# A change to a kernel

A Trainium2 kernel in Tile for eight cores. Each change is traced through the code before it is run; then its result is given, and at the end why.

## The inputs

From the reference program:

~~~python
D_MODEL = 1024
BATCH = 1
SEQ = 512
DEPTH = 1
HEAD_DIM = 64
MIX_WIDTH = D_MODEL
FOX_WIDTH = MIX_WIDTH // 2
SB_WIDTH = MIX_WIDTH - FOX_WIDTH
N_FOX_HEADS = FOX_WIDTH // HEAD_DIM
N_SB_HEADS = SB_WIDTH // HEAD_DIM
IN_PROJ_WIDTH = 3 * FOX_WIDTH + 3 * SB_WIDTH + N_FOX_HEADS
Q_BLOCK = 128
N_MEM = 256
N_XATTN_HEADS = 4
XATTN_HEAD_DIM = D_MODEL // N_XATTN_HEADS
N_GROUPS = 4
EXPERTS_PER_GROUP = 4
N_EXPERTS = N_GROUPS * EXPERTS_PER_GROUP
TOP_K_IN_GROUP = 2
D_FF_EXPERT = D_MODEL // 4
EPS = 1e-6
kernel_name = "hymba_fox_stickbreak_hmoe_layer"
_drawn_inputs = setup_float32
def setup_float32(seed: int = 0) -> dict:
    key = jax.random.key(0)
    ks = jax.random.split(key, 24)
    f32 = jnp.float32
    nrm = lambda k, shape, scale: jax.random.normal(k, shape, f32) * scale
    gain = lambda k, shape: 1.0 + 0.02 * jax.random.normal(k, shape, f32)
    L = DEPTH
    return {
        "x": jax.random.normal(ks[0], (BATCH, SEQ, D_MODEL), f32),
        "mem": jax.random.normal(ks[1], (BATCH, N_MEM, D_MODEL), f32),
        "norm_mix": gain(ks[2], (L, D_MODEL)),
        "w_in": nrm(ks[3], (L, D_MODEL, IN_PROJ_WIDTH), D_MODEL ** -0.5),
        "b_forget": 3.0 + 0.5 * jax.random.normal(ks[4], (L, N_FOX_HEADS), f32),
        "norm_fox_out": gain(ks[5], (L, FOX_WIDTH)),
        "norm_sb_out": gain(ks[6], (L, SB_WIDTH)),
        "w_out": nrm(ks[7], (L, MIX_WIDTH, D_MODEL), MIX_WIDTH ** -0.5),
        "norm_xattn": gain(ks[8], (L, D_MODEL)),
        "norm_mem": gain(ks[9], (L, D_MODEL)),
        "w_xq": nrm(ks[10], (L, D_MODEL, D_MODEL), D_MODEL ** -0.5),
        "w_xkv": nrm(ks[11], (L, D_MODEL, 2 * D_MODEL), D_MODEL ** -0.5),
        "w_xo": nrm(ks[12], (L, D_MODEL, D_MODEL), D_MODEL ** -0.5),
        "norm_ffn": gain(ks[13], (L, D_MODEL)),
        "w_router_group": nrm(ks[14], (L, D_MODEL, N_GROUPS), D_MODEL ** -0.5),
        "b_router_group": nrm(ks[15], (L, N_GROUPS), 0.01),
        "w_router_expert": nrm(ks[16], (L, D_MODEL, N_EXPERTS), D_MODEL ** -0.5),
        "b_router_expert": nrm(ks[17], (L, N_EXPERTS), 0.01),
        "w_exp_gate": nrm(ks[18], (L, N_EXPERTS, D_MODEL, D_FF_EXPERT), D_MODEL ** -0.5),
        "w_exp_up": nrm(ks[19], (L, N_EXPERTS, D_MODEL, D_FF_EXPERT), D_MODEL ** -0.5),
        "w_exp_down": nrm(ks[20], (L, N_EXPERTS, D_FF_EXPERT, D_MODEL), D_FF_EXPERT ** -0.5),
        "norm_final": gain(ks[21], (D_MODEL,)),
    }
def setup_float32(seed=0):
    import zlib
    import numpy as np
    out = dict(_drawn_inputs(seed))
    spreads = {}
    factors = {'norm_fox_out': 3.122,
     'norm_sb_out': 3.081,
     'norm_xattn': 8.0,
     'norm_mem': 8.0,
     'norm_ffn': 2.87,
     'b_router_group': 64.0,
     'b_router_expert': 6.866,
     'norm_final': 7.56}
    for name, (base, spread) in spreads.items():
        noise = np.random.default_rng([zlib.crc32(name.encode()), seed]).standard_normal(out[name].shape)
        drawn = base * np.exp(spread * noise) if base else spread * noise
        out[name] = __import__('jax').numpy.asarray(drawn.astype(out[name].dtype))
    for name, factor in factors.items():
        out[name] = (out[name] * factor).astype(out[name].dtype)
    return out
def setup_inputs():
    return {k: jnp.asarray(v).astype(jnp.bfloat16) for k, v in setup_float32(0).items()}
~~~

## The kernel

This version passes the check below. Parts that the changes do not touch are left out, as marked.

~~~python
import contextlib
import numpy as np
import ml_dtypes
import concourse.bass as bass
import concourse.tile as tile
from concourse import mybir
BF = mybir.dt.bfloat16
H16 = mybir.dt.float16
F32 = mybir.dt.float32
FR = mybir.dt.float32r
ACT = mybir.ActivationFunctionType
ALU = mybir.AluOpType
AX = mybir.AxisListType
GROUPS = [list(range(8))]
ALL8 = ("core_a", "core_b", "hbm")
PAIRS = ("core_b", "hbm", "core_a")
EPS = 1e-6
NEG = -1e30
def input_shard_spec():
    return {
        "mem": (None, ALL8, None),
        "b_forget": (None, ALL8),
        "w_xo": (None, ("core_a", "core_b"), "hbm"),
        "w_exp_gate": (None, PAIRS, None, None),
        "w_exp_up": (None, PAIRS, None, None),
        "w_exp_down": (None, PAIRS, None, None),
    }
# ... lines 28 to 46 left out
    fold = (r // 2 == c // 2).astype(np.float32)
    return ident.astype(bf), ident.astype(np.float32), tb.astype(bf), tf.astype(np.float32), ts.astype(bf), fold
def kernel(tc, ins, outs):
    nc = tc.nc
    out = outs[0]
    V, S, T, P, Y = nc.vector, nc.scalar, nc.tensor, nc.gpsimd, nc.sync
    idb_d, idf_d, tb_d, tf_d, ts_d, fold_d = (nc.inline_tensor(a, name=n) for a, n in zip(
        _tables(), ("idb_const", "idf_const", "tb_const", "tf_const", "ts_const", "fold_const")))
    ET = mybir.EngineType
    es = contextlib.ExitStack()
    with es:
# ... lines 58 to 60 left out
        def sb(shape, dt, name, tag=None):
            return wp.tile(shape, dt, name=name, tag=tag or name)
        def cb_(shape, dt, name):
            return cp_.tile(shape, dt, name=name)
        def bank(name, shape=None, dt=F32):
            return ps.tile(shape or [128, 512], dt, name=name, tag="bank")
        @contextlib.contextmanager
        def collective(shared_outs, sems):
            with tc.collective(replica_groups=GROUPS, shared_outs=shared_outs, sems=sems) as cc:
                def send(dst, src, sem, repeat=None, rearrange=None):
                    if repeat:
                        inc = cc.remote_dma_broadcast_einops(dst, src, remote_sem=cc.sems[sem], repeat=repeat)
                    else:
                        inc = cc.remote_dma_broadcast_einops(dst, src, remote_sem=cc.sems[sem], rearrange=rearrange)
                    return lambda: cc.wait_inc(cc.sems[sem], inc, acquire=[dst])
                yield cc, send
        def mm(o, l, r, start, stop=True):
            T.matmul(o, lhsT=l, rhs=r, start=start, stop=stop, skip_group_check=True)
        epst = cb_([128, 1], F32, "epst")
        V.memset(epst[:], EPS)
        def rstd(dst, src, n, name):
            t = sb(list(dst.shape), F32, f"rstd_{name}")
            S.activation(t[:], src, ACT.Ln, scale=1.0 / n, bias=epst[0:dst.shape[0], :])
            S.activation(dst, t[:], ACT.Exp, scale=-0.5)
        LNEXP = "natural_log_exp_and_others"
        es.enter_context(tc.manual_schedule(engines={ET.PE, ET.Activation, ET.DVE, ET.SP}))
        mraw = cb_([32, 1024], BF, "mraw")
        Y.dma_start(out=mraw[:], in_=ins["mem"][0])
        xraw = sb([128, 4, 1024], BF, "xraw")
        for i in range(4):
            Y.dma_start(out=xraw[:, i, :], in_=ins["x"][0, i * 128:(i + 1) * 128, :])
        idb = cb_([128, 128], BF, "idb")
        S.dma_start(out=idb[:], in_=idb_d[:, :])
# ... lines 94 to 98 left out
        P.dma_start(out=idf[:], in_=idf_d[:, :])
        identF = idf[:]
        identR = idf[:].bitcast(FR)
        S.preload_act_table_set(LNEXP)
        pid = Y.partition_id()
        w_in = ins["w_in"][0].rearrange("(k p) n -> p k n", p=128)
        wraw = sb([128, 8, 385], BF, "wraw")
        for j, base in enumerate((512, 2048, 0, 1536)):
            Y.dma_start(out=wraw[:, :, j * 64:(j + 1) * 64], in_=w_in[:, :, bass.ds(pid * 64 + base, 64)])
        Y.dma_start(out=wraw[:, :, 384:385], in_=w_in[:, :, bass.ds(pid + 3072, 1)], allow_slow_non_contiguous=True)
        tb = cb_([128, 640], BF, "tb")
        Y.dma_start(out=tb[:], in_=tb_d[:, :])
        mask_qk, mask_kq, mask_sb, ones, blk = (tb[:, i * 128:(i + 1) * 128] for i in range(5))
        for j, base in enumerate((1024, 2560)):
            Y.dma_start(out=wraw[:, :, 256 + j * 64:320 + j * 64], in_=w_in[:, :, bass.ds(pid * 64 + base, 64)])
        w_xkv = ins["w_xkv"][0].rearrange("(k p) n -> p k n", p=128)
        wkv = cb_([128, 8, 384], BF, "wkv")
        Y.dma_start(out=wkv[:, :, 0:128], in_=w_xkv[:, :, bass.ds(pid * 128, 128)])
        tf = cb_([128, 640], F32, "tf")
        Y.dma_start(out=tf[:], in_=tf_d[:, :])
# ... lines 119 to 121 left out
        Y.dma_start(out=xown[:], in_=ins["x"][0, bass.ds(pid * 64, 64), :])
        Y.dma_start(out=wkv[:, :, 128:384], in_=w_xkv[:, :, bass.ds((pid // 2) * 256 + 1024, 256)])
        wxo = cb_([128, 2, 512], BF, "wxo")
        Y.dma_start(out=wxo[:], in_=ins["w_xo"][0].rearrange("(k p) n -> p k n", p=128))
        wout = cb_([128, 8, 1024], BF, "wout")
        Y.dma_start(out=wout[0:64, :, :], in_=ins["w_out"][0, 0:512, :].rearrange("(k p) n -> p k n", p=64))
        Y.dma_start(out=wout[64:128, :, :], in_=ins["w_out"][0, 512:1024, :].rearrange("(k p) n -> p k n", p=64))
# ... lines 129 to 131 left out
        P.dma_start(out=gstage[16:24, :], in_=ins["norm_final"].rearrange("(k p) -> k p", p=128))
        P.dma_start(out=gstage[24:32, 0:64], in_=ins["norm_fox_out"][0].rearrange("(k p) -> k p", p=64))
        P.dma_start(out=gstage[24:32, 64:128], in_=ins["norm_sb_out"][0].rearrange("(k p) -> k p", p=64))
        bfr = cb_([1, 1], BF, "bfr")
        P.dma_start(out=bfr[:], in_=ins["b_forget"][:, :])
# ... lines 137 to 143 left out
        ssx = sb([128, 4], F32, "ssx")
        ssm = sb([32, 1], F32, "ssm")
        rsm = sb([32, 1], F32, "rsm")
        ms = sb([32, 1024], F32, "ms")
        qxz = sb([128, 8, 128], H16, "qxz")
        wz = cb_([128, 512], BF, "wz")
# ... lines 150 to 153 left out
        kb32 = sb([128, 512], F32, "kb")
        V.memset(kk32[64:128, :], 0.0)
        V.memset(kb32[0:64, :], 0.0)
        kk, kb_ = kk32[:].bitcast(FR), kb32[:].bitcast(FR)
        V.memset(zrow[:], 0.0)
        V.tensor_tensor_reduce(msq[:], mraw[:], mraw[:], 1.0, 0.0, ALU.mult, ALU.add, ssm[:])
        rstd(rsm[:], ssm[:], 1024, "m")
        def keep_warm(n):
            warm = bank("warm")
            for _ in range(n):
                mm(warm[:], wz[:, 0:128], wz[:], True)
        keep_warm(9)
        g0p = bank("g0p", [128, 16], BF)
        T.transpose(g0p[:], gst0[:], ident[0:16, 0:16])
        g_mm = cb_([128, 16], F32, "g_mm")
        V.memset(va[:], 1.0)
        V.memset(vb[:], 0.0)
        V.tensor_scalar(ms[:], mraw[:], rsm[:], None, op0=ALU.mult)
        V.tensor_copy(g_mm[:], g0p[:])
        g_mix, g_mem = g_mm[:, 0:8], g_mm[:, 8:16]
        S.activation(junk[:], xraw[:, 0, :], ACT.Square, accum_out=ssx[:, 0:1])
        S.activation(junk[:], xraw[:, 1, :], ACT.Square, accum_out=ssx[:, 1:2])
        S.activation(junk[:], xraw[:, 3, :], ACT.Square, accum_out=ssx[:, 3:4])
        uT = sb([128, 8, 512], FR, "uT", "big16")
        tps = [bank(f"tp{b}", [128, 2, 512], BF) for b in range(4)]
        def x_transposes(i):
            for k in range(8):
                T.transpose(tps[k // 2][:, k % 2, i * 128:(i + 1) * 128], xraw[:, i, k * 128:(k + 1) * 128], ident)
        x_transposes(0)
        x_transposes(1)
        mtp = bank("mtp", [128, 8, 32])
        for k in range(8):
            T.transpose(mtp[:, k, :], ms[:, k * 128:(k + 1) * 128], identF[0:32, 0:32])
        x_transposes(2)
        x_transposes(3)
        keep_warm(3)
        V.tensor_tensor_reduce(junk2[:], xraw[:, 2, :], xraw[:, 2, :], 1.0, 0.0, ALU.mult, ALU.add, ssx[:, 2:3])
        rsx = sb([128, 4], F32, "rsx")
        rsxh = sb([128, 2, 4], BF, "rsxh")
        def evict(k):
            S.activation(uT[:, k, :], tps[k // 2][:, k % 2, :], ACT.Copy, scale=g_mix[:, k:k + 1])
            V.tensor_scalar(uT[:, 4 + k, :], tps[2 + k // 2][:, k % 2, :], g_mix[:, 4 + k:5 + k], None, op0=ALU.mult)
        evict(0)
        rstd(rsx[:], ssx[:], 1024, "x")
        evict(1)
        V.tensor_copy(rsxh[:, 0], rsx[:])
# ... lines 200 to 202 left out
        m32 = sb([128, 8, 32], F32, "m32")
        V.tensor_tensor(m32[:], mtp[:], g_mem.unsqueeze(2).to_broadcast([128, 8, 32]), op=ALU.mult)
        wf = sb([128, 8, 385], FR, "wf", "w12")
        for j in range(4):
            P.tensor_copy(wf[:, :, j * 64:(j + 1) * 64], wraw[:, :, j * 64:(j + 1) * 64])
        P.tensor_copy(wf[:, :, 384:385], wraw[:, :, 384:385])
        P.tensor_copy(wf[:, :, 256:384], wraw[:, :, 256:384])
        mhl = sb([128, 8, 2, 32], H16, "mhl")
        P.tensor_copy(mhl[:, :, 0, :], m32[:])
        P.tensor_tensor(mhl[:, :, 1, :], m32[:], mhl[:, :, 0, :], op=ALU.subtract)
        mnT = sb([128, 8, 8, 2, 32], H16, "mnT", "t8a")
        mnTv = mnT[:].rearrange("p r k h t -> p r (k h t)")
        with collective([mnTv], 1) as (cc, send):
            send(mnTv, mhl[:].rearrange("p k h t -> p (k h t)"), 0, repeat="R p f -> S p R f")()
        KO = (0, 4, 1, 5, 2, 6, 3, 7)
        def proj(p, c0, c1, n0=0, n1=8):
            for n_ in range(n0, n1):
                k = KO[n_]
                mm(p, wf[:, k, c0:c1], uT[:, k, :], n_ == 0, n_ == 7)
# ... lines 222 to 227 left out
        for t in range(2):
            for i in range(4):
                mm(rsp[:, i * 128:(i + 1) * 128], rsxh[:, t, i:i + 1].to_broadcast([128, 128]), ident, t == 0 and i == 0)
        proj(pk[:], 0, 128, 4, 8)
        proj(pq[:], 128, 256)
        rsb = sb([128, 512], F32, "rsb")
        S.copy(rsb[:], rsp[:])
        S.preload_act_table(ACT.Softplus)
        V.scalar_tensor_tensor(kb_[64:128, :], pk[64:128, :], 0.125, rsb[64:128, :], ALU.mult, ALU.mult)
        V.scalar_tensor_tensor(kk[0:64, :], pk[0:64, :], 0.125, rsb[0:64, :], ALU.mult, ALU.mult)
        bneg = sb([1, 1], F32, "bneg")
        V.tensor_scalar(bneg[:], bfr[:], -1.0, None, op0=ALU.mult)
        V.tensor_tensor(qq[:], pq[:], rsb[:], op=ALU.mult)
        pf_ = bank("pf_", [1, 512])
# ... lines 242 to 256 left out
        for kb in (3, 1, 2):
            S.activation(spv[kb], zt[kb], ACT.Softplus)
        S.preload_act_table_set(LNEXP)
        s1a, s1b, s1c = bank("s1a"), bank("s1b"), bank("s1c")
        s1 = [s1b[:, 384:512], s1c[:, 0:256], s1b[:, 0:384], s1a[:, 0:512]]
        SO = (3, 1, 2, 0)
# ... lines 263 to 265 left out
        for i in SO:
            mm(s1[i][:, i * 128:(i + 1) * 128], ident, mask_qk, False)
        Kf = sb([128, 8, 2, 256], H16, "Kf", "xraw")
        og = sb([128, 8, 64], F32, "og")
        VWf = sb([128, 8, 2, 512], H16, "VWf", "big16")
        Kfv = Kf[:].rearrange("p r h f -> p r (h f)")
        VWfv = VWf[:].rearrange("p r h f -> p r (h f)")
        col_b = collective([Kfv, og[:], VWfv], 3)
        cc, send = col_b.__enter__()
# ... lines 275 to 292 left out
        def load_wxq(k0, k1):
            Y.dma_start(out=wxq[:, k0:k1], in_=ins["w_xq"][0, k0 * 128:k1 * 128].rearrange("(k p) n -> p k n", p=128))
# ... lines 295 to 306 left out
        pf = sb([128, 1280], FR, "pf")
        pfv = [pf[:, off[i]:off[i] + 512 - 128 * i] for i in range(4)]
        s2 = [bank("s2") for _ in range(4)]
        def fox_p(kb):
            n = 512 - 128 * kb
            mm(s2[kb][:, 0:n], kk[:, kb * 128:(kb + 1) * 128], qq[:, kb * 128:512], True)
            mm(s2[kb][:, 0:128], ident, mask_kq, False)
            for i in range(kb, 4):
                mm(s2[kb][:, (i - kb) * 128:(i - kb + 1) * 128], nm[:, i:i + 1].to_broadcast([128, 128]), ident, False)
            S.activation(pfv[kb], s2[kb][:, 0:n], ACT.Exp, bias=cc_[:, kb:kb + 1])
# ... lines 317 to 339 left out
        for cs in halves:
            S.activation(rden[:, cs], rden[:, cs], ACT.Exp, scale=-1.0)
            V.tensor_tensor(oTf[0:64, cs], po[0:64, cs], rden[:, cs], op=ALU.mult)
        wait_o = send(og[:], oT[:], 1, rearrange="R p S t -> S p R t")
        wait_o()
        hb = [bank("ha", [128, 4, 64]), bank("hb", [128, 4, 64])]
        def hc(c):
            return hb[c // 4][:, c % 4, :]
# ... lines 348 to 350 left out
        G = cb_([128, 32], F32, "G")
# ... lines 352 to 366 left out
        V.tensor_tensor(khl[:, 1, :], pkm[:], khl[:, 0, :], op=ALU.subtract)
        wait_k = send(Kfv, khl[:].rearrange("p h f -> p (h f)"), 0, repeat="R p f -> S p R f")
        pvt = bank("pvt", [128, 2, 256])
        def pvt_mm(d):
            for k in range(8):
                mm(pvt[:, d, :], wkv[:, k, 128 + d * 128:256 + d * 128], mnT[:, :, k, 0, :], d == 0 and k == 0)
# ... lines 373 to 387 left out
        for j in range(2):
# ... lines 389 to 391 left out
            S.copy(vw[:, j, :], pvw[:])
        wait_v = send(VWfv, vw[:].rearrange("p h f -> p (h f)"), 2, repeat="R p f -> S p R f")
        wait_v()
        col_b.__exit__(None, None, None)
# ... lines 396 to 408 left out
        Y.dma_start(out=wr[:, :, 0:4], in_=ins["w_router_group"][0].rearrange("(k p) n -> p k n", p=128), allow_slow_non_contiguous=True)
        Y.dma_start(out=wr[:, :, 4:20], in_=ins["w_router_expert"][0].rearrange("(k p) n -> p k n", p=128), allow_slow_non_contiguous=True)
        Y.dma_start(out=rb[:, 0:4], in_=ins["b_router_group"][:, :].to_broadcast([64, 4]))
        Y.dma_start(out=rb[:, 4:20], in_=ins["b_router_expert"][:, :].to_broadcast([64, 16]))
        ts = cb_([64, 128], BF, "ts")
        upto, slotno = ts[:, 0:64], ts[:, 64:128]
        Y.dma_start(out=ts[:], in_=ts_d[:, :])
        fold = sb([128, 128], F32, "fold", "junk2")
        Y.dma_start(out=fold[:], in_=fold_d[:, :])
        gfb_ = sb([128, 512], BF, "gfb", "junk")
# ... lines 419 to 421 left out
        def load_gu(e):
            Y.dma_start(out=wg[:, e], in_=ins["w_exp_gate"][0, e].rearrange("(k p) n -> p k n", p=128))
            Y.dma_start(out=wu[:, e], in_=ins["w_exp_up"][0, e].rearrange("(k p) n -> p k n", p=128))
        load_gu(0)
        def out_mm(a):
            for c in range(8):
                for k in range(8):
                    mm(hc(c), wout[:, k, c * 128:(c + 1) * 128], a[:, k, :], False)
# ... lines 430 to 435 left out
        for b in range(2):
# ... lines 437 to 439 left out
            V.tensor_tensor(hx32[:, sl, :], hb[b][:], gxb, op=ALU.mult)
            S.activation(sq2[:, sl, :], hb[b][:], ACT.Square)
            V.tensor_tensor(hxl[:, sl, :], hx32[:, sl, :], hxh[:, sl, :], op=ALU.subtract)
        pxq = [bank("pxqa", [128, 4, 64]), bank("pxqb", [128, 4, 64])]
        def xq(half, a, k0, k1, first=False):
            for c in range(4):
                for k in range(k0, k1):
                    cc = 4 * half + c
                    mm(pxq[half][:, c, :], wxq[:, k, cc * 128:(cc + 1) * 128], a[:, k, :], first and c == 0 and k == 0)
        xq(0, hxh, 0, 4, True)
        xq(1, hxh, 0, 4, True)
# ... lines 451 to 457 left out
        rsx2 = sb([128, 64], F32, "rsx2")
        rstd(rsx2[:], pss2[:], 1024, "2")
        rsx3 = sb([128, 64], F32, "rsx3")
        V.tensor_scalar(rsx3[:], rsx2[:], 0.0625, None, op0=ALU.mult)
        V.tensor_copy(wg[0:1, 1, 0, 0:1], rsx3[0:1, 0:1])
        load_gu(1)
        qx32 = sb([128, 8, 64], F32, "qx32", "qx32")
        qxl = sb([128, 8, 64], H16, "qxl")
        rs3b = rsx3[:].unsqueeze(1).to_broadcast([128, 4, 64])
        pl = bank("pl", [128, 2, 256])
        plt = [bank("plt0", [128, 2, 2, 64]), bank("plt1", [128, 2, 2, 64])]
        started = [False, False]
        for hf in range(2):
            sl = slice(4 * hf, 4 * hf + 4)
            qz = qxz[:, sl, hf * 64:hf * 64 + 64]
            V.tensor_tensor(qz, pxq[hf][:], rs3b, op=ALU.mult)
            V.tensor_tensor(qx32[:, sl, :], pxq[hf][:], rs3b, op=ALU.mult)
            V.tensor_tensor(qxl[:, sl, :], qx32[:, sl, :], qz, op=ALU.subtract)
            for par in range(2):
                for d in range(2):
                    c = 2 * (2 * hf + par) + d
                    mm(pl[:, par, :], qxz[:, c, :], Kf[:, c, 0, :], hf == 0 and par == 0 and d == 0)
        for hf in range(2):
            for kt, lo in ((0, 0), (1, 0), (0, 1)):
                for par in range(2):
                    for j in range(2):
                        for d in range(2):
                            c = 2 * (2 * hf + par) + d
                            q_ = qxl[:, c, :] if lo else qxz[:, c, hf * 64:hf * 64 + 64]
                            mm(plt[par][:, j, hf, :], Kf[:, c, kt, j * 128:(j + 1) * 128], q_, not started[par])
                            started[par] = True
        xmx = sb([128, 2], F32, "xmx")
        V.tensor_reduce(xmx[:], pl[:], axis=AX.X, op=ALU.max)
        xnm = sb([128, 2], BF, "xnm")
        V.tensor_scalar(xnm[:], xmx[:], -1.0, None, op0=ALU.mult)
        wrf = sb([128, 8, 20], F32, "wrf")
        V.tensor_copy(wrf[:], wr[:])
# ... lines 495 to 497 left out
        for par in range(2):
            for j in range(2):
                mm(plt[par][:, j].rearrange("p a b -> p (a b)"), xnm[:, par:par + 1].to_broadcast([128, 128]), ident, False)
            S.activation(pxt[:, par], plt[par][:].rearrange("p j a b -> p j (a b)"), ACT.Exp)
        pxd = [bank("pxd0", [128, 128]), bank("pxd1", [128, 128])]
        for par in range(2):
# ... lines 504 to 506 left out
            S.activation(rxd[:, par], rxd[:, par], ACT.Exp, scale=-1.0)
            V.tensor_tensor(pxn[:, par], pxt[:, par], rxd[:, par].unsqueeze(1).to_broadcast([128, 2, 128]), op=ALU.mult)
        keep_warm(2)
        def vw_mm(par, half):
            for c in range(4 * half, 4 * half + 4):
                for hf in range(2):
                    for j in range(2):
                        mm(hc(c), VWf[:, 2 * (2 * hf + par) + half, j, (c % 4) * 128:(c % 4) * 128 + 128],
                           pxn[:, par, j, hf * 64:hf * 64 + 64], False)
        vw_mm(0, 0)
        vw_mm(0, 1)
        vw_mm(1, 0)
        vw_mm(1, 1)
        CAP = 32
        ug = sb([128, 2, 8, 4, CAP], BF, "ug", "w12")
        gtall = sb([128, 8, 2 * CAP + 2], BF, "gtall", "pf")
        yrecv = sb([128, 4, 8, 2, CAP], BF, "yrecv", "t8a")
        usend = sb([128, 2, 2, 4, 4, CAP], BF, "usend", "big16")
        gsend = sb([128, 2, 4, 2 * CAP + 2], BF, "gsend")
        ysend = sb([128, 4, 8, 2, CAP], BF, "ysend", "xraw")
        sgall = sb([128, 4, 8 * CAP], BF, "sgall", "spz")
        hidall = sb([128, 4, 8, CAP], BF, "hidall", "pz")
        ysm = sb([128, 8, 128], BF, "ysm", "t1")
        ofg = sb([128, 8, 512], BF, "ofg", "wxq")
        rsg = sb([128, 8], F32, "rsg")
        def moe_outs(yr):
            return [ug[:].rearrange("p h r k t -> p (h r k t)"), gtall[:].rearrange("p r f -> p (r f)"),
                    yr[:].rearrange("p q r c t -> p (q r c t)")]
        col_c = collective(moe_outs(yrecv), 7)
        _, send = col_c.__enter__()
        h3g = sb([128, 8, 64], F32, "h3g", "vb")
        h3 = sb([128, 4, 64, 2], F32, "h3", "va")
        sq3 = sb([128, 8, 64], BF, "sq3")
        for b in range(2):
            sl = slice(4 * b, 4 * b + 4)
            V.tensor_tensor(h3g[:, sl, :], hb[b][:], g_ffn[:, sl].unsqueeze(2).to_broadcast([128, 4, 64]), op=ALU.mult)
            S.activation(sq3[:, sl, :], hb[b][:], ACT.Square)
        V.tensor_copy(wd[0:1, 0, 0, 0:1], h3g[0:1, 4, 0:1])
        for e in range(2):
# ... lines 546 to 553 left out
        for k in range(8):
            T.transpose(ptok[k // 4][:, (k % 4) * 128:(k % 4) * 128 + 128], h3g[:, k, :], identF)
        for b in range(2):
            S.copy(h3[:, :, :, b], hb[b][:])
        rs3 = sb([64, 1], F32, "rs3")
        rstd(rs3[:], prt[:, 20:21], 1024, "3")
        lg = sb([64, 20], F32, "lg")
        V.scalar_tensor_tensor(lg[:], prt[:, 0:20], rs3[:], rb[:], ALU.mult, ALU.add)
        utok = sb([64, 1024], BF, "utok", "kb")
        S.mul(utok[:, 0:512], ptok[0][:], rs3[:])
        S.mul(utok[:, 512:1024], ptok[1][:], rs3[:])
        gm = sb([64, 1], F32, "gm")
        V.tensor_reduce(gm[:], lg[:, 0:4], axis=AX.X, op=ALU.max)
        ingr = sb([64, 4], BF, "ingr")
        V.tensor_scalar(ingr[:], lg[:, 0:4], gm[:], None, op0=ALU.is_ge)
        outgr = sb([64, 4], BF, "outgr")
        V.tensor_scalar(outgr[:], lg[:, 0:4], gm[:], 512.0, op0=ALU.is_lt, op1=ALU.mult)
# ... lines 571 to 573 left out
        mm(pos[0:64, 0:4], ident[0:64, 0:64], outgr[:], False)
        htok = [bank("htok0", [128, 256]), bank("htok1", [128, 256])]
        def residual(c):
            mm(htok[c // 2][:, (c % 2) * 128:(c % 2) * 128 + 128], h3[:, c].rearrange("p a b -> p (a b)"), identF, c % 2 == 0)
        residual(0)
        residual(1)
        sel = sb([64, 2, 4, CAP], BF, "sel")
        def select(t, src):
            V.tensor_tensor(sel[:, t], slotno[:, t * CAP:(t + 1) * CAP].unsqueeze(1).to_broadcast([64, 4, CAP]),
                            src.unsqueeze(2).to_broadcast([64, 4, CAP]), op=ALU.is_equal)
            return sel[:, t].rearrange("p g s -> p (g s)")
        sel0 = select(0, pos[0:64, 0:4])
        cm = sb([128, 1], F32, "cm")
        V.tensor_reduce(cm[:], pos[:, 4:8], axis=AX.X, op=ALU.max)
        posm = sb([64, 4], F32, "posm")
        V.tensor_copy(posm[:], pos[0:64, 0:4])
        def gather(sl, send):
            for h in range(2):
                for m in range(2):
                    gu = bank("gu", [128, 4, 4, CAP])
                    for k in range(4):
                        mm(gu[:, k].rearrange("p g s -> p (g s)"), utok[:, (4 * h + k) * 128:(4 * h + k) * 128 + 128], sl, k == 0)
                    (V.tensor_copy if m else S.copy)(usend[:, h, m].rearrange("p g k s -> p k g s"), gu[:])
                send(ug[:, h].rearrange("p r k t -> p r (k t)"), usend[:, h].rearrange("p m g k s -> p (m g) (k s)"), h,
                     rearrange="R p S f -> S p R f")()
        gather(sel0, send)
        residual(2)
        residual(3)
        P.tensor_copy(gsend[:, :, :, 2 * CAP:2 * CAP + 2].rearrange("p m g x -> p (m g) x"),
                      cm[:].unsqueeze(2).to_broadcast([128, 8, 2]))
        gmn = sb([64, 1], F32, "gmn")
        V.tensor_scalar(gmn[:], gm[:], -1.0, None, op0=ALU.mult)
        ge = sb([64, 4], F32, "ge")
        gs = sb([64, 1], F32, "gs")
        S.activation(ge[:], lg[:, 0:4], ACT.Exp, bias=gmn[:], accum_out=gs[:])
        gpen = sb([64, 4], F32, "gpen")
        V.tensor_scalar(gpen[:], lg[:, 0:4], gm[:], NEG, op0=ALU.is_lt, op1=ALU.mult)
        el = sb([64, 16], F32, "el")
        V.tensor_tensor(el[:].rearrange("p (g e) -> p g e", g=4), lg[:, 4:20].rearrange("p (g e) -> p g e", g=4),
                        gpen[:].unsqueeze(2).to_broadcast([64, 4, 4]), op=ALU.add)
        t8 = sb([64, 8], F32, "t8")
        V.max(t8[:], el[:])
        n1 = sb([64, 1], F32, "n1")
        V.tensor_scalar(n1[:], t8[:, 0:1], -1.0, None, op0=ALU.mult)
        ee = sb([64, 16], F32, "ee")
        S.activation(ee[:], el[:], ACT.Exp, bias=n1[:])
        e2 = sb([64, 1], F32, "e2")
        S.activation(e2[:], t8[:, 1:2], ACT.Exp, bias=n1[:])
        S.preload_act_table(ACT.Silu)
        den = sb([64, 1], F32, "den")
        V.tensor_scalar(den[:], e2[:], 1.0, gs[:], op0=ALU.add, op1=ALU.mult)
        rdn = sb([64, 1], F32, "rdn")
        V.reciprocal(rdn[:], den[:])
        em = sb([64, 16], F32, "em")
        V.tensor_scalar(em[:], el[:], t8[:, 1:2], rdn[:], op0=ALU.is_ge, op1=ALU.mult)
        eg = sb([64, 16], F32, "eg")
        V.tensor_tensor(eg[:], em[:], ee[:], op=ALU.mult)
        gi = sb([64, 4], F32, "gi")
        V.tensor_reduce(gi[:], eg[:].rearrange("p (g e) -> p e g", g=4), axis=AX.X, op=ALU.add)
        gib = sb([64, 4], BF, "gib")
        V.tensor_copy(gib[:], gi[:])
        def gates(sl, send):
            pg_ = bank("pg_", [128, 2, 2, 4, CAP])
            for x in range(4):
                mm(pg_[:, x // 2, x % 2].rearrange("p g s -> p (g s)"), gib[:, x:x + 1].to_broadcast([64, 128]), sl, x == 0)
            for m in range(2):
                V.tensor_copy(gsend[:, m, :, 0:2 * CAP].rearrange("p g (e s) -> p e g s", e=2), pg_[:, m])
            send(gtall[:], gsend[:].rearrange("p m g f -> p (m g) f"), 2, rearrange="R p S f -> S p R f")()
        def sel_spread(t):
            sx = sb([64, 2, 4, 2, CAP], BF, "selx")
            V.memset(sx[:], 0.0)
            for a in range(2):
                V.tensor_copy(sx[:, a, :, a], sel[:, t])
            return sx
        def sel_tokens(sx, name):
            pst = bank("pst", [128, 2, 2, 64], BF)
            for a in range(2):
                for gp in range(2):
                    T.transpose(pst[:, gp, a], sx[:, a, 2 * gp:2 * gp + 2].rearrange("p g a s -> p (g a s)"), ident[0:64, 0:64])
            st = sb([128, 2, 128], BF, name)
            V.tensor_copy(st[:].rearrange("p g (t a) -> p g a t", a=2), pst[:])
            return st
        def ffn_mm(p, w, e, f, h):
            for k in range(4):
                mm(p[:], w[:, e, 4 * h + k, f * 128:(f + 1) * 128], ug[:, h, :, k, :], h == 0 and k == 0, h == 1 and k == 3)
        def silu(e, f, pg):
            sg = sgall[:, 2 * e + f, :].rearrange("p (r s) -> p r s", r=8)
            S.activation(sg, pg[:], ACT.Silu)
        def gated(e, f, pu):
            i = 2 * e + f
            sg = sgall[:, i, :].rearrange("p (r s) -> p r s", r=8)
            V.tensor_tensor(sg, sg, gtall[:, :, e * CAP:(e + 1) * CAP], op=ALU.mult)
            V.tensor_tensor(hidall[:, i], pu[:], sg, op=ALU.mult)
        def ffn(e, f):
            pg, pu = bank("pg", [128, 8, CAP]), bank("pu", [128, 8, CAP])
            for p, w in ((pg, wg), (pu, wu)):
                for h in range(2):
                    ffn_mm(p, w, e, f, h)
                if w is wg:
                    silu(e, f, pg)
            gated(e, f, pu)
        def down(q0, n, yr, send):
            pys = [[bank("py", [128, 8, CAP]) for _ in range(2)] for _ in range(n)]
            for i0, i1 in ((0, 3), (3, 4)):
                for j in range(n):
                    q = q0 + j
                    for a in range(2):
                        c = q + 4 * a
                        for i in range(i0, i1):
                            mm(pys[j][a][:], wd[:, i // 2, i % 2, c * 128:(c + 1) * 128], hidall[:, i], i == 0, i == 3)
                    if i1 == 4:
                        S.copy(ysend[:, q, :, 0], pys[j][0][:])
                        V.tensor_copy(ysend[:, q, :, 1], pys[j][1][:])
                        send(yr[:, q].rearrange("p r c t -> p r (c t)"), ysend[:, q].rearrange("p r c t -> p r (c t)"), 3 + q,
                             rearrange="R p S f -> S p R f")()
        def slots(q, yr):
            yp = bank("yp", [128, 2, 128])
            for gp in range(2):
                for m in range(2):
                    r = 4 * m + 2 * gp
                    mm(yp[:, gp], yr[:, q, r:r + 2].rearrange("p r c t -> p (r c t)"), ident, gp == 0 and m == 0)
            (S.copy if q == 3 else V.tensor_copy)(ysm[:, 2 * q:2 * q + 2], yp[:])
        def scatter(q, st):
            for a in range(2):
                mm(htok[q // 2][:, (q % 2) * 128:(q % 2) * 128 + 128], st[:, a], ysm[:, 2 * q + a], False)
        first = [[bank("pg", [128, 8, CAP]), bank("pu", [128, 8, CAP])] for _ in range(2)]
        for f in range(2):
            for p, w in zip(first[f], (wg, wu)):
                ffn_mm(p, w, 0, f, 0)
        gates(sel0, send)
        sx0 = sel_spread(0)
        for f in range(2):
            for p, w in zip(first[f], (wg, wu)):
                ffn_mm(p, w, 0, f, 1)
                if w is wg:
                    silu(0, f, p)
        for f in range(2):
            gated(0, f, first[f][1])
        selT0 = sel_tokens(sx0, "selT0")
        for f in range(2):
            ffn(1, f)
        fl = sb([1, 1], F32, "fl")
        fli = sb([1, 1], mybir.dt.int32, "fli")
        V.tensor_reduce(fl[:], gtall[0:1, :, 2 * CAP], axis=AX.X, op=ALU.max)
        V.tensor_copy(fli[:], fl[:])
        down(0, 2, yrecv, send)
        down(2, 1, yrecv, send)
        down(3, 1, yrecv, send)
        col_c.__exit__(None, None, None)
        longest = nc.values_load(fli[0:1, 0:1], min_val=0, max_val=64)
        with tc.If(longest > CAP):
            yrecv2 = sb([128, 4, 8, 2, CAP], BF, "yrecv2", "wraw")
            sel1 = select(1, posm[:])
            with collective(moe_outs(yrecv2), 7) as (_, send2):
                gather(sel1, send2)
                gates(sel1, send2)
                selT1 = sel_tokens(sel_spread(1), "selT1")
                for e in range(2):
                    for f in range(2):
                        ffn(e, f)
                for q in range(4):
                    down(q, 1, yrecv2, send2)
                for q in range(4):
                    slots(q, yrecv2)
                    scatter(q, selT1)
        S.preload_act_table_set(LNEXP)
        ofu = sb([128, 512], BF, "ofu", "rden")
        ofv = [ofg[:, :, q * 128:(q + 1) * 128] for q in range(4)]
        sqf = sb([128, 512], BF, "sqf")
        ssf = sb([128, 4], F32, "ssf")
        pf1 = bank("pf1", [128, 1])
        with tc.collective(replica_groups=GROUPS, shared_outs=[ofg[:].rearrange("p r d -> p (r d)"), rsg[:]], sems=1) as cc:
            incs = []
            for q in range(4):
                slots(q, yrecv)
            for b in range(2):
                for q in (2 * b, 2 * b + 1):
                    scatter(q, selT0)
                cb = slice(b * 256, b * 256 + 256)
                V.tensor_tensor(ofu[:, cb], htok[b][:], gfb_[:, cb], op=ALU.mult)
                for q in (2 * b, 2 * b + 1):
                    incs.append(cc.remote_dma_broadcast_einops(ofv[q], ofu[:, q * 128:(q + 1) * 128], remote_sem=cc.sems[0], repeat="R p f -> S p R f"))
                S.activation(sqf[:, cb], htok[b][:], ACT.Square, accum_out=ssf[:, b:b + 1])
            for b in range(2):
                mm(pf1[:], fold[:], ssf[:, b:b + 1], b == 0, b == 1)
            rsf = sb([128, 1], F32, "rsf")
            rstd(rsf[:], pf1[:], 1024, "f")
            incs.append(cc.remote_dma_broadcast_einops(rsg[:].unsqueeze(2), rsf[:], remote_sem=cc.sems[0], repeat="R p f -> S p R f"))
            cc.wait_inc(cc.sems[0], sum(incs), acquire=[rsg[:], ofg[:].rearrange("p r d -> p (r d)")])
            outv = out[0].rearrange("(r p) (h d) -> (p h) r d", p=64, h=2)
            for r in range(8):
                if r in (3, 7):
                    S.mul(ofg[:, r, :], ofg[:, r, :], rsg[:, r:r + 1])
                else:
                    V.tensor_scalar(ofg[:, r, :], ofg[:, r, :], rsg[:, r:r + 1], None, op0=ALU.mult)
                if r % 2:
                    Y.dma_start(out=outv[:, r - 1:r + 1, :], in_=ofg[:, r - 1:r + 1, :])
~~~

## The check

Each version is built for the chip and then run in the instruction-level simulator with its race detector on. The run must end, and the outputs must be finite and agree with the reference within bounds. A version can fail by a data race, a semaphore race, a deadlock, NaN or inf, wrong values, a read of memory that it has not written, or a refusal by the build. The simulator fills memory that was never written with NaN and refuses most reads of bytes that still belong to an earlier tile. Tile gives a tile its slot at its first write; tiles of one tag take their slots in the order in which the code first writes them, while other ready work may be reordered; a deadlock over slots is found when the kernel is built.

## Change 1, to the kernel above

~~~diff
--- before.py
+++ after.py
@@ -157,7 +157,6 @@
         kk, kb_ = kk32[:].bitcast(FR), kb32[:].bitcast(FR)
         V.memset(zrow[:], 0.0)
         V.tensor_tensor_reduce(msq[:], mraw[:], mraw[:], 1.0, 0.0, ALU.mult, ALU.add, ssm[:])
-        rstd(rsm[:], ssm[:], 1024, "m")
         def keep_warm(n):
             warm = bank("warm")
             for _ in range(n):
@@ -168,11 +167,11 @@
         g_mm = cb_([128, 16], F32, "g_mm")
         V.memset(va[:], 1.0)
         V.memset(vb[:], 0.0)
-        V.tensor_scalar(ms[:], mraw[:], rsm[:], None, op0=ALU.mult)
         V.tensor_copy(g_mm[:], g0p[:])
         g_mix, g_mem = g_mm[:, 0:8], g_mm[:, 8:16]
         S.activation(junk[:], xraw[:, 0, :], ACT.Square, accum_out=ssx[:, 0:1])
         S.activation(junk[:], xraw[:, 1, :], ACT.Square, accum_out=ssx[:, 1:2])
+        rstd(rsm[:], ssm[:], 1024, "m")
         S.activation(junk[:], xraw[:, 3, :], ACT.Square, accum_out=ssx[:, 3:4])
         uT = sb([128, 8, 512], FR, "uT", "big16")
         tps = [bank(f"tp{b}", [128, 2, 512], BF) for b in range(4)]
@@ -181,13 +180,14 @@
                 T.transpose(tps[k // 2][:, k % 2, i * 128:(i + 1) * 128], xraw[:, i, k * 128:(k + 1) * 128], ident)
         x_transposes(0)
         x_transposes(1)
-        mtp = bank("mtp", [128, 8, 32])
-        for k in range(8):
-            T.transpose(mtp[:, k, :], ms[:, k * 128:(k + 1) * 128], identF[0:32, 0:32])
         x_transposes(2)
         x_transposes(3)
         keep_warm(3)
         V.tensor_tensor_reduce(junk2[:], xraw[:, 2, :], xraw[:, 2, :], 1.0, 0.0, ALU.mult, ALU.add, ssx[:, 2:3])
+        V.tensor_scalar(ms[:], mraw[:], rsm[:], None, op0=ALU.mult)
+        mtp = bank("mtp", [128, 8, 32])
+        for k in range(8):
+            T.transpose(mtp[:, k, :], ms[:, k * 128:(k + 1) * 128], identF[0:32, 0:32])
         rsx = sb([128, 4], F32, "rsx")
         rsxh = sb([128, 2, 4], BF, "rsxh")
         def evict(k):
@@ -519,21 +519,34 @@
         vw_mm(1, 1)
         CAP = 32
         ug = sb([128, 2, 8, 4, CAP], BF, "ug", "w12")
-        gtall = sb([128, 8, 2 * CAP + 2], BF, "gtall", "pf")
+        gtall = sb([128, 8, 2 * CAP], BF, "gtall", "pf")
         yrecv = sb([128, 4, 8, 2, CAP], BF, "yrecv", "t8a")
-        usend = sb([128, 2, 2, 4, 4, CAP], BF, "usend", "big16")
-        gsend = sb([128, 2, 4, 2 * CAP + 2], BF, "gsend")
-        ysend = sb([128, 4, 8, 2, CAP], BF, "ysend", "xraw")
+        big = sb([128, 2, 2048], BF, "big", "big16")
+        usend = big[:, 0].rearrange("p (h m g k s) -> p h m g k s", h=2, m=2, g=4, k=4)
+        ysend = big[:, 1].rearrange("p (q r c t) -> p q r c t", q=4, r=8, c=2)
+        second = sb([128, 4096], BF, "second", "xraw")
+        ug2 = second[:, 0:2048].rearrange("p (h r k t) -> p h r k t", h=2, r=8, k=4)
+        gtall2 = second[:, 2048:2048 + 8 * (2 * CAP)].rearrange("p (r f) -> p r f", r=8)
+        yrecv2 = sb([128, 4, 8, 2, CAP], BF, "yrecv2", "wraw")
+        gsend = sb([128, 2, 4, 2 * CAP], BF, "gsend")
         sgall = sb([128, 4, 8 * CAP], BF, "sgall", "spz")
         hidall = sb([128, 4, 8, CAP], BF, "hidall", "pz")
         ysm = sb([128, 8, 128], BF, "ysm", "t1")
         ofg = sb([128, 8, 512], BF, "ofg", "wxq")
         rsg = sb([128, 8], F32, "rsg")
-        def moe_outs(yr):
-            return [ug[:].rearrange("p h r k t -> p (h r k t)"), gtall[:].rearrange("p r f -> p (r f)"),
-                    yr[:].rearrange("p q r c t -> p (q r c t)")]
-        col_c = collective(moe_outs(yrecv), 7)
-        _, send = col_c.__enter__()
+        flg = sb([128, 8], F32, "flg")
+        col_c = collective([t.rearrange(d) for t, d in (
+            (ug[:], "p h r k t -> p (h r k t)"), (gtall[:], "p r f -> p (r f)"), (yrecv[:], "p q r c t -> p (q r c t)"),
+            (yrecv2[:], "p q r c t -> p (q r c t)"), (ofg[:], "p r d -> p (r d)"))] + [second[:], rsg[:], flg[:]], 11)
+        CC, send = col_c.__enter__()
+        def batch(sem):
+            incs, dsts = [], []
+            def send_(dst, src, _, rearrange=None, repeat=None):
+                kw = dict(rearrange=rearrange) if rearrange else dict(repeat=repeat)
+                incs.append(CC.remote_dma_broadcast_einops(dst, src, remote_sem=CC.sems[sem], **kw))
+                dsts.append(dst)
+                return lambda: None
+            return send_, lambda: CC.wait_inc(CC.sems[sem], sum(incs), acquire=dsts)
         h3g = sb([128, 8, 64], F32, "h3g", "vb")
         h3 = sb([128, 4, 64, 2], F32, "h3", "va")
         sq3 = sb([128, 8, 64], BF, "sq3")
@@ -585,9 +598,10 @@
         sel0 = select(0, pos[0:64, 0:4])
         cm = sb([128, 1], F32, "cm")
         V.tensor_reduce(cm[:], pos[:, 4:8], axis=AX.X, op=ALU.max)
+        send(flg[:].unsqueeze(2), cm[:], 10, repeat="R p f -> S p R f")()
         posm = sb([64, 4], F32, "posm")
         V.tensor_copy(posm[:], pos[0:64, 0:4])
-        def gather(sl, send):
+        def gather(sl, ug, send):
             for h in range(2):
                 for m in range(2):
                     gu = bank("gu", [128, 4, 4, CAP])
@@ -596,11 +610,14 @@
                     (V.tensor_copy if m else S.copy)(usend[:, h, m].rearrange("p g k s -> p k g s"), gu[:])
                 send(ug[:, h].rearrange("p r k t -> p r (k t)"), usend[:, h].rearrange("p m g k s -> p (m g) (k s)"), h,
                      rearrange="R p S f -> S p R f")()
-        gather(sel0, send)
+        gather(sel0, ug, send)
         residual(2)
         residual(3)
-        P.tensor_copy(gsend[:, :, :, 2 * CAP:2 * CAP + 2].rearrange("p m g x -> p (m g) x"),
-                      cm[:].unsqueeze(2).to_broadcast([128, 8, 2]))
+        keep_warm(2)
+        fl = sb([1, 1], F32, "fl")
+        fli = sb([1, 1], mybir.dt.int32, "fli")
+        V.tensor_reduce(fl[:], flg[0:1, :], axis=AX.X, op=ALU.max)
+        V.tensor_copy(fli[:], fl[:])
         gmn = sb([64, 1], F32, "gmn")
         V.tensor_scalar(gmn[:], gm[:], -1.0, None, op0=ALU.mult)
         ge = sb([64, 4], F32, "ge")
@@ -619,7 +636,6 @@
         S.activation(ee[:], el[:], ACT.Exp, bias=n1[:])
         e2 = sb([64, 1], F32, "e2")
         S.activation(e2[:], t8[:, 1:2], ACT.Exp, bias=n1[:])
-        S.preload_act_table(ACT.Silu)
         den = sb([64, 1], F32, "den")
         V.tensor_scalar(den[:], e2[:], 1.0, gs[:], op0=ALU.add, op1=ALU.mult)
         rdn = sb([64, 1], F32, "rdn")
@@ -632,13 +648,13 @@
         V.tensor_reduce(gi[:], eg[:].rearrange("p (g e) -> p e g", g=4), axis=AX.X, op=ALU.add)
         gib = sb([64, 4], BF, "gib")
         V.tensor_copy(gib[:], gi[:])
-        def gates(sl, send):
+        def gates(sl, gtall, send):
             pg_ = bank("pg_", [128, 2, 2, 4, CAP])
             for x in range(4):
                 mm(pg_[:, x // 2, x % 2].rearrange("p g s -> p (g s)"), gib[:, x:x + 1].to_broadcast([64, 128]), sl, x == 0)
             for m in range(2):
                 V.tensor_copy(gsend[:, m, :, 0:2 * CAP].rearrange("p g (e s) -> p e g s", e=2), pg_[:, m])
-            send(gtall[:], gsend[:].rearrange("p m g f -> p (m g) f"), 2, rearrange="R p S f -> S p R f")()
+            send(gtall, gsend[:].rearrange("p m g f -> p (m g) f"), 2, rearrange="R p S f -> S p R f")()
         def sel_spread(t):
             sx = sb([64, 2, 4, 2, CAP], BF, "selx")
             V.memset(sx[:], 0.0)
@@ -653,25 +669,25 @@
             st = sb([128, 2, 128], BF, name)
             V.tensor_copy(st[:].rearrange("p g (t a) -> p g a t", a=2), pst[:])
             return st
-        def ffn_mm(p, w, e, f, h):
+        def ffn_mm(p, w, e, f, h, ug=ug):
             for k in range(4):
                 mm(p[:], w[:, e, 4 * h + k, f * 128:(f + 1) * 128], ug[:, h, :, k, :], h == 0 and k == 0, h == 1 and k == 3)
         def silu(e, f, pg):
             sg = sgall[:, 2 * e + f, :].rearrange("p (r s) -> p r s", r=8)
             S.activation(sg, pg[:], ACT.Silu)
-        def gated(e, f, pu):
+        def gated(e, f, pu, gtall=gtall):
             i = 2 * e + f
             sg = sgall[:, i, :].rearrange("p (r s) -> p r s", r=8)
             V.tensor_tensor(sg, sg, gtall[:, :, e * CAP:(e + 1) * CAP], op=ALU.mult)
             V.tensor_tensor(hidall[:, i], pu[:], sg, op=ALU.mult)
-        def ffn(e, f):
+        def ffn(e, f, ug=ug, gtall=gtall):
             pg, pu = bank("pg", [128, 8, CAP]), bank("pu", [128, 8, CAP])
             for p, w in ((pg, wg), (pu, wu)):
                 for h in range(2):
-                    ffn_mm(p, w, e, f, h)
+                    ffn_mm(p, w, e, f, h, ug)
                 if w is wg:
                     silu(e, f, pg)
-            gated(e, f, pu)
+            gated(e, f, pu, gtall)
         def down(q0, n, yr, send):
             pys = [[bank("py", [128, 8, CAP]) for _ in range(2)] for _ in range(n)]
             for i0, i1 in ((0, 3), (3, 4)):
@@ -696,11 +712,30 @@
         def scatter(q, st):
             for a in range(2):
                 mm(htok[q // 2][:, (q % 2) * 128:(q % 2) * 128 + 128], st[:, a], ysm[:, 2 * q + a], False)
+        longest = nc.values_load(fli[0:1, 0:1], min_val=0, max_val=64)
+        with tc.If(longest > CAP):
+            send_u, wait_u = batch(8)
+            send_y, wait_y = batch(9)
+            sel1 = select(1, posm[:])
+            gather(sel1, ug2, send_u)
+            gates(sel1, gtall2, send_u)
+            wait_u()
+            selT1 = sel_tokens(sel_spread(1), "selT1")
+            for e in range(2):
+                for f in range(2):
+                    ffn(e, f, ug2, gtall2)
+            for q in range(4):
+                down(q, 1, yrecv2, send_y)
+            wait_y()
+            for q in range(4):
+                slots(q, yrecv2)
+                scatter(q, selT1)
+        S.preload_act_table(ACT.Silu)
         first = [[bank("pg", [128, 8, CAP]), bank("pu", [128, 8, CAP])] for _ in range(2)]
         for f in range(2):
             for p, w in zip(first[f], (wg, wu)):
                 ffn_mm(p, w, 0, f, 0)
-        gates(sel0, send)
+        gates(sel0, gtall[:], send)
         sx0 = sel_spread(0)
         for f in range(2):
             for p, w in zip(first[f], (wg, wu)):
@@ -712,59 +747,38 @@
         selT0 = sel_tokens(sx0, "selT0")
         for f in range(2):
             ffn(1, f)
-        fl = sb([1, 1], F32, "fl")
-        fli = sb([1, 1], mybir.dt.int32, "fli")
-        V.tensor_reduce(fl[:], gtall[0:1, :, 2 * CAP], axis=AX.X, op=ALU.max)
-        V.tensor_copy(fli[:], fl[:])
+        S.preload_act_table_set(LNEXP)
         down(0, 2, yrecv, send)
         down(2, 1, yrecv, send)
         down(3, 1, yrecv, send)
-        col_c.__exit__(None, None, None)
-        longest = nc.values_load(fli[0:1, 0:1], min_val=0, max_val=64)
-        with tc.If(longest > CAP):
-            yrecv2 = sb([128, 4, 8, 2, CAP], BF, "yrecv2", "wraw")
-            sel1 = select(1, posm[:])
-            with collective(moe_outs(yrecv2), 7) as (_, send2):
-                gather(sel1, send2)
-                gates(sel1, send2)
-                selT1 = sel_tokens(sel_spread(1), "selT1")
-                for e in range(2):
-                    for f in range(2):
-                        ffn(e, f)
-                for q in range(4):
-                    down(q, 1, yrecv2, send2)
-                for q in range(4):
-                    slots(q, yrecv2)
-                    scatter(q, selT1)
-        S.preload_act_table_set(LNEXP)
         ofu = sb([128, 512], BF, "ofu", "rden")
         ofv = [ofg[:, :, q * 128:(q + 1) * 128] for q in range(4)]
         sqf = sb([128, 512], BF, "sqf")
         ssf = sb([128, 4], F32, "ssf")
         pf1 = bank("pf1", [128, 1])
-        with tc.collective(replica_groups=GROUPS, shared_outs=[ofg[:].rearrange("p r d -> p (r d)"), rsg[:]], sems=1) as cc:
-            incs = []
-            for q in range(4):
-                slots(q, yrecv)
-            for b in range(2):
-                for q in (2 * b, 2 * b + 1):
-                    scatter(q, selT0)
-                cb = slice(b * 256, b * 256 + 256)
-                V.tensor_tensor(ofu[:, cb], htok[b][:], gfb_[:, cb], op=ALU.mult)
-                for q in (2 * b, 2 * b + 1):
-                    incs.append(cc.remote_dma_broadcast_einops(ofv[q], ofu[:, q * 128:(q + 1) * 128], remote_sem=cc.sems[0], repeat="R p f -> S p R f"))
-                S.activation(sqf[:, cb], htok[b][:], ACT.Square, accum_out=ssf[:, b:b + 1])
-            for b in range(2):
-                mm(pf1[:], fold[:], ssf[:, b:b + 1], b == 0, b == 1)
-            rsf = sb([128, 1], F32, "rsf")
-            rstd(rsf[:], pf1[:], 1024, "f")
-            incs.append(cc.remote_dma_broadcast_einops(rsg[:].unsqueeze(2), rsf[:], remote_sem=cc.sems[0], repeat="R p f -> S p R f"))
-            cc.wait_inc(cc.sems[0], sum(incs), acquire=[rsg[:], ofg[:].rearrange("p r d -> p (r d)")])
-            outv = out[0].rearrange("(r p) (h d) -> (p h) r d", p=64, h=2)
-            for r in range(8):
-                if r in (3, 7):
-                    S.mul(ofg[:, r, :], ofg[:, r, :], rsg[:, r:r + 1])
-                else:
-                    V.tensor_scalar(ofg[:, r, :], ofg[:, r, :], rsg[:, r:r + 1], None, op0=ALU.mult)
-                if r % 2:
-                    Y.dma_start(out=outv[:, r - 1:r + 1, :], in_=ofg[:, r - 1:r + 1, :])
+        incs = []
+        for q in range(4):
+            slots(q, yrecv)
+        for b in range(2):
+            for q in (2 * b, 2 * b + 1):
+                scatter(q, selT0)
+            cb = slice(b * 256, b * 256 + 256)
+            V.tensor_tensor(ofu[:, cb], htok[b][:], gfb_[:, cb], op=ALU.mult)
+            for q in (2 * b, 2 * b + 1):
+                incs.append(CC.remote_dma_broadcast_einops(ofv[q], ofu[:, q * 128:(q + 1) * 128], remote_sem=CC.sems[7], repeat="R p f -> S p R f"))
+            S.activation(sqf[:, cb], htok[b][:], ACT.Square, accum_out=ssf[:, b:b + 1])
+        for b in range(2):
+            mm(pf1[:], fold[:], ssf[:, b:b + 1], b == 0, b == 1)
+        rsf = sb([128, 1], F32, "rsf")
+        rstd(rsf[:], pf1[:], 1024, "f")
+        incs.append(CC.remote_dma_broadcast_einops(rsg[:].unsqueeze(2), rsf[:], remote_sem=CC.sems[7], repeat="R p f -> S p R f"))
+        CC.wait_inc(CC.sems[7], sum(incs), acquire=[rsg[:], ofg[:].rearrange("p r d -> p (r d)")])
+        outv = out[0].rearrange("(r p) (h d) -> (p h) r d", p=64, h=2)
+        for r in range(8):
+            if r in (3, 7):
+                S.mul(ofg[:, r, :], ofg[:, r, :], rsg[:, r:r + 1])
+            else:
+                V.tensor_scalar(ofg[:, r, :], ofg[:, r, :], rsg[:, r:r + 1], None, op0=ALU.mult)
+            if r % 2:
+                Y.dma_start(out=outv[:, r - 1:r + 1, :], in_=ofg[:, r - 1:r + 1, :])
+        col_c.__exit__(None, None, None)
~~~

### Trace

1. Hunks in order.
 - `rstd(rsm…)` moves behind two ACT squares. The `ms` scaling and the `mtp` transposes move behind `keep_warm(3)`, touching tag "bank".
 - `gtall` and `gsend` lose two columns. `usend` and `ysend` become halves of `big` (tag "big16"). `second` (tag "xraw") carries `ug2` and `gtall2`. `yrecv2` ("wraw") and `flg` are declared early.
 - One collective with 11 semaphores replaces three; `batch` is new.
 - `flg` is sent on semaphore 10. `fl`, `fli` move up, `keep_warm(2)` is added, and the `P.tensor_copy` of counts goes.
 - The Silu preload moves below the `If`. Helpers gain parameters.
 - The `If` moves ahead of the first-round FFN.
 - LNEXP preload moves ahead of `down`. The last exchange uses `CC.sems[7]`, and the collective closes after the output DMAs.

2. Can the moved `mtp` form a cycle? ACT order is square 0, square 1, Ln, Exp for `rsm`, square 3. Ln needs `ssm`, written by the earlier `V.tensor_tensor_reduce(msq…)`. DVE then runs the `junk2` reduce, then `ms`. PE runs `x_transposes(0..3)`, `keep_warm(3)`, then `mtp`, which needs `ms`. None of DVE's instructions up to `ms` needs anything PE issues after `mtp`; `g_mm` needs only `g0p`, earlier on PE. No back edge exists.

3. Banks there: first warm, `g0p`, `tp0..3`, second warm, `mtp`. That is eight 2 KiB banks if nothing were freed, and PSUM has eight. The warm banks have no reader and `g0p` ends at `g_mm`, so later banks get slots without needing `mtp` consumed. `mtp` is 8 x 32 x 4 = 1024 bytes, one bank. `m32` reads it after all eight transposes, and `rsm` and `ms` are written before being read.

4. Shapes. `usend`: 2·2·4·4·32 = 2048 elements, exactly `big[:, 0]`. `ysend`: 4·8·2·32 = 2048, exactly `big[:, 1]`. `ug2`: 2·8·4·32 = 2048, elements 0 to 2047 of `second`. `gtall2`: 8·64 = 512, elements 2048 to 2559 of 4096. The views are disjoint. `big` takes 8 KiB where `uT` took 16 KiB; `second` takes 8192 bytes, as `xraw` did; `yrecv2` takes 4096 against `wraw`'s 6160. Space growth is only `flg`, 32 bytes.

5. Do the new tag tenants evict live data? Before `col_c`, `Kf` is last read by the `plt` matmuls and `VWf` by `vw_mm(1, 1)`; `wxq` by `xq`; `wraw` by the early P copies. All precede the first writes of `second`, `big`, `ofg` and `yrecv2`. Lines 396 to 408, 419 to 421 and 546 to 553 are left out, so tags of tiles such as `wd`, `wg` and `wr` are not visible. The printed tags close this; an unseen tenant of "wxq" or "wraw" first written after `col_c` opens stays possible but unsupported.

6. Is the branch decision the same on all cores? `send(flg[:].unsqueeze(2), cm[:], 10, repeat="R p f -> S p R f")()` sends each core's [128,1] into one of eight columns everywhere, in the form `rsg` uses. The wait acquires `flg`; then `V.tensor_reduce(fl[:], flg[0:1, :], …)` takes the max of eight values on partition 0. Every core gets the same `longest`, so all enter the `If` or none do. `fli` is written before `values_load`. Each core sends before waiting, so no cross-core wait cycle.

7. Semaphores. `gather(sel0)` uses 0 and 1, gates 2, `down` 3 to 6, the tail 7, batches 8 and 9, flags 10: eleven, as declared. Does any semaphore see two rounds? In the branch, `send_` ignores its third argument: `gather` h=0, h=1 and `gates` post to 8, and one `wait_u` takes `sum(incs)` for three sends. `down` q=0..3 posts to 9, with `wait_y` for the sum of four. Every increment of each is included in its single wait, so an intermediate value cannot release it. Semaphore 7 gets four `ofv` sends and one `rsg` send and a sum wait. This closes.

8. Can a fast peer overwrite a receiver still reading? Original rounds shared `ug` and `gtall` but reopened a collective. Now round 2 lands in `ug2`, `gtall2`, `yrecv2`; round 1 in `ug`, `gtall`, `yrecv`. A peer ahead in `down` writes `yrecv`, which nobody has used yet. `ofg` and `rsg` are written once. Remote destinations are never reused inside the collective, and their previous tenants are covered at entry because each is listed in `shared_outs`.

9. Are source buffers safe? `usend` is sent in `gather(sel0)` and rewritten in the branch; `gsend` and `ysend` are rewritten after the branch. A receive wait shows arrivals here, not that this core's own sends have finished reading. So this needs the sender's own DMA completion. The source is an operand of a traced instruction, and write-after-read on a tile comes from its access history in Tile; nothing here bypasses it with hand-made waits on the source. How the remote DMA reports its local read is not printed. The Trainium skill does not say; residual risk.

10. Does the branch read everything written? `posm` is copied from `pos` before; `gib` is written before the `If`; `utok` is still live; `usend` is fully written for both h and m. `gsend` is 64 columns and all are written by two copies of [4,2,32]. No column keeps the dropped count. `ffn(e, f, ug2, gtall2)` passes the views on to `ffn_mm` and `gated`, so the defaults do not leak. `wg`, `wu` and `wd` loads were issued earlier.

11. Accumulation in `htok`. `residual(0)` and `residual(2)` start the two banks; `residual(1)`, `residual(3)` follow with start False. All four precede the `If`. Branch `scatter` adds with False, later `scatter(q, selT0)` adds the rest. The Trainium skill's PSUM page says a matmul without `first_mm` adds where the bit is set, and only a `first_mm` in that bank clears bits; no other tile holds these banks. The sum is independent of round order apart from rounding.

12. Bank pressure in the branch: `htok` 2, `gu`, `pg_` or `pst` 1, later `pg`+`pu` 2, or `py` 2, or `yp` 1. After it, `first` 4, `pg_` 1, `htok` 2 make 7, and `pst` fits. Added `keep_warm(2)` needs one unread bank.

13. Tables. Inside the branch Silu runs before the moved Silu preload. Is the set wrong there? The Trainium skill's ScalarE page says a pass puts a load before each activation that needs one, so the preload is placement only. Before `rstd(…, "f")`, LNEXP is loaded again after the last `silu`.

14. Removed waits: round 2 and the tail each used to open a collective of their own. Steps 7 and 8 give each later use a wait and a separate destination. The final `CC.wait_inc` acquires `rsg` and `ofg` before the multiplies, and the close follows the output DMAs.

15. Weighing: no printed line yields a certain fault. The riskiest accesses are the rewritten `usend`, `gsend` and `ysend` (step 9) and remote sends in an `If` within an outer collective. Remote destinations are closed by the separate `ug2`, `gtall2`, `yrecv2` and semaphores 8 and 9. A pass is expected; a data race on a source buffer, or a slot problem on an unseen tag, is the main alternative.

Verdict before the run: it passes the check (chance of passing: 69 in 100).

### Result

The version passed the check.

## Why change 1 passed

A near version produced NaN or inf:

~~~text
concourse.bass_interp.WorkerFailure: Worker process crashed during simulation: 1 (exit code 1), 2 (exit code 1), 3 (exit code 1), 4 (exit code 1), 5 (exit code 1), 6 (exit code 1), 7 (exit code 1), 8 (exit code 1)
Worker 1 raised bass_rust.NonfiniteError: mtp_235 has 32768 nan elements, 100%
(The other workers' errors are in this exception's `raised`, and on stderr.)
~~~

From that version to this one (the hunks that bear on the fault; 8 others are left out):

~~~diff
--- before.py
+++ after.py
@@ -183,10 +183,10 @@
         x_transposes(2)
         x_transposes(3)
+        keep_warm(3)
+        V.tensor_tensor_reduce(junk2[:], xraw[:, 2, :], xraw[:, 2, :], 1.0, 0.0, ALU.mult, ALU.add, ssx[:, 2:3])
+        V.tensor_scalar(ms[:], mraw[:], rsm[:], None, op0=ALU.mult)
         mtp = bank("mtp", [128, 8, 32])
         for k in range(8):
             T.transpose(mtp[:, k, :], ms[:, k * 128:(k + 1) * 128], identF[0:32, 0:32])
-        keep_warm(3)
-        V.tensor_tensor_reduce(junk2[:], xraw[:, 2, :], xraw[:, 2, :], 1.0, 0.0, ALU.mult, ALU.add, ssx[:, 2:3])
-        V.tensor_scalar(ms[:], mraw[:], rsm[:], None, op0=ALU.mult)
         rsx = sb([128, 4], F32, "rsx")
         rsxh = sb([128, 2, 4], BF, "rsxh")
~~~

The change moves `rstd(rsm[:], ssm[:], 1024, "m")`, the `ms` scaling and the `mtp` transposes. The place easiest to break is the order of the last two. In code order `V.tensor_scalar(ms[:], mraw[:], rsm[:], None, op0=ALU.mult)` now stands directly above `mtp = bank("mtp", [128, 8, 32])`, so each `T.transpose(mtp[:, k, :], ms[...], ...)` reads bytes already written by an earlier line, and Tile orders the DVE write before the PE reads.

The near version has those transposes above `keep_warm(3)` and the scaling below. Tile tracks dependencies from the code's order, so the transposes there depend on no write of `ms`. They read never-written memory, which the simulator fills with NaN. The message fits: `mtp_235 has 32768 nan elements, 100%`, and 128 · 8 · 32 = 32768, the whole tile. The rule comes from the check's text and from Tile's dependency tracking; the message names only the `mtp` tile, so `ms` as the source is read from the code. The unchanged kernel was protected by scaling `ms` before `x_transposes(0)`.

The eight other hunks between the two versions are not printed; the hunk shown is enough by itself to make that NaN.

The trace in hindsight. The forecast was right. Steps 2 and 3 decided it: PE needs `ms`, DVE reaches `ms` without waiting on anything after `mtp`, and "`rsm` and `ms` are written before being read" is the condition the near version breaks. One clause of step 11 is too wide: by the Trainium skill's PSUM page a transpose of 1- or 2-byte elements also clears its bank's bits, not `first_mm` alone. None of the printed ones writes an `htok` bank, so the step's conclusion stands. Step 5 rested partly on left-out lines (unseen tenants of the tags), as did the `wd` load in step 10; step 8's entry cover through `shared_outs` and step 9's source-buffer order rested on builder behaviour. The pass settles the slot doubts of steps 5 and 12 for this build, and shows no source-buffer race in the simulated run. Nothing printed shows whether `longest > CAP` held, so execution of the branch arm stays open. Nothing here was run on a chip.

To carry over. When a change delays a producer and its consumer past other work, check that the producing line still stands above the consuming line in code order: Tile derives the dependency from that order, so a read placed above its only write gets no wait for that write.
